# A change to a kernel

A Trainium2 kernel in Tile. Each change is traced through the code before it is run; then its result is given, and at the end why.

## The inputs

From the reference program:

~~~python
D_MODEL = 1024
BATCH = 1
SEQ = 256
DEPTH = 2
GRID_W = 64
CTX_LEN = 256
NORM_EPS = 1e-6
N_MOD = 6
RET_HEADS = 4
RET_DK = 128
RET_DV = 256
RET_QK = RET_HEADS * RET_DK
RET_V = RET_HEADS * RET_DV
RET_CHUNK = 128
ROPE_BASE = 10000.0
CONV_W = 512
CONV_K = 3
POOL_WINDOWS = (2, 4, 8, 16)
POOL_GROUPS = 4
POOL_GDIM = 128
POOL_W = POOL_GROUPS * POOL_GDIM
N_BRANCH = 3
IN_SPLITS = (RET_QK, RET_QK, RET_V, RET_V, CONV_W, CONV_W, CONV_W, POOL_W, N_BRANCH * D_MODEL)
IN_WIDTH = 2 * RET_QK + 2 * RET_V + 3 * CONV_W + POOL_W + N_BRANCH * D_MODEL
N_GROUPS = 4
EXP_PER_GROUP = 4
N_EXPERTS = N_GROUPS * EXP_PER_GROUP
TOP_K_INNER = 2
D_FF_EXPERT = 512
kernel_name = 'hybrid_retention_conv_pool_hmoe_dit'
_drawn_inputs = setup_inputs
def setup_inputs(seed: int = 0) -> dict:
    key = jax.random.key(seed)
    ks = jax.random.split(key, 26)
    f32 = jnp.float32
    def nrm(k, shape, scale):
        return jax.random.normal(k, shape, f32) * scale
    D = D_MODEL
    decay_base = jnp.log(2.0 ** jnp.arange(5, 5 + RET_HEADS, dtype=f32) - 1.0)
    return {
        'x': nrm(ks[0], (BATCH, SEQ, D), 1.0),
        'c': nrm(ks[1], (BATCH, D), 1.0),
        'ctx': nrm(ks[2], (BATCH, CTX_LEN, D), 1.0),
        'c_ctx': nrm(ks[3], (D,), 1.0),
        'w_ada': nrm(ks[4], (DEPTH, D, N_MOD * D), 0.5 * D ** -0.5),
        'b_ada': nrm(ks[5], (DEPTH, N_MOD * D), 0.02),
        'norm1': 1.0 + nrm(ks[6], (DEPTH, D), 0.05),
        'norm2': 1.0 + nrm(ks[7], (DEPTH, D), 0.05),
        'w_in': nrm(ks[8], (DEPTH, D, IN_WIDTH), D ** -0.5),
        'ret_decay': decay_base[None, None, :] + nrm(ks[9], (DEPTH, 2, RET_HEADS), 0.1),
        'conv_w': nrm(ks[10], (DEPTH, CONV_K, CONV_W), CONV_K ** -0.5),
        'pool_w': nrm(ks[11], (DEPTH, POOL_GROUPS, POOL_GDIM, POOL_GDIM), POOL_GDIM ** -0.5),
        'pool_scale': 1.0 + nrm(ks[12], (DEPTH, POOL_W), 0.1),
        'w_ret_out': nrm(ks[13], (DEPTH, RET_V, D), RET_V ** -0.5),
        'w_conv_out': nrm(ks[14], (DEPTH, CONV_W, D), CONV_W ** -0.5),
        'w_pool_out': nrm(ks[15], (DEPTH, POOL_W, D), POOL_W ** -0.5),
        'w_o': nrm(ks[16], (DEPTH, D, D), D ** -0.5),
        'w_rg': nrm(ks[17], (DEPTH, D, N_GROUPS), D ** -0.5),
        'b_rg': nrm(ks[18], (DEPTH, N_GROUPS), 0.01),
        'w_re': nrm(ks[19], (DEPTH, D, N_EXPERTS), D ** -0.5),
        'b_re': nrm(ks[20], (DEPTH, N_EXPERTS), 0.01),
        'w1': nrm(ks[21], (DEPTH, N_EXPERTS, D, D_FF_EXPERT), D ** -0.5),
        'w3': nrm(ks[22], (DEPTH, N_EXPERTS, D, D_FF_EXPERT), D ** -0.5),
        'w2': nrm(ks[23], (DEPTH, N_EXPERTS, D_FF_EXPERT, D), D_FF_EXPERT ** -0.5),
        'final_norm': 1.0 + nrm(ks[24], (D,), 0.05),
    }
def setup_inputs(seed=0):
    import zlib
    import numpy as np
    out = dict(_drawn_inputs(seed))
    spreads = {}
    factors = {'b_rg': 7.793, 'b_re': 23.523}
    for name, (base, spread) in spreads.items():
        noise = np.random.default_rng([zlib.crc32(name.encode()), seed]).standard_normal(out[name].shape)
        drawn = base * np.exp(spread * noise) if base else spread * noise
        out[name] = jnp.asarray(drawn.astype(out[name].dtype))
    for name, factor in factors.items():
        out[name] = (out[name] * factor).astype(out[name].dtype)
    return out
~~~

## The kernel

This version passes the check below. Parts that the changes do not touch are left out, as marked.

~~~python
import numpy as np
import concourse.bass as bass
import concourse.tile as tile
from concourse import mybir
F32 = mybir.dt.float32
F32R = mybir.dt.float32r
BF = mybir.dt.bfloat16
F16 = mybir.dt.float16
I32 = mybir.dt.int32
AF = mybir.ActivationFunctionType
OP = mybir.AluOpType
AX = mybir.AxisListType
PSUM = bass.MemoryType.PSUM
DRAM = bass.MemoryType.DRAM
P = 128
D = 1024
KD = D // P
S = 256
NL = 2
H = 4
FF = 512
NE = 16
EPS = 1e-6
RSCALE = float(np.float32(128.0) ** np.float32(-0.5))
WIN = (2, 4, 8, 16)
PIECES = 88
NOVF = (7, 7)
GROUPS = ((2,) * 8, (2,) * 4)
YB = (4, 2)
PRE = (2,2)
POP = (3, 3)
GTB = 5
RATE = (0.6,0.4)
RAW, SPL = 4, 4
RAWX = (10,10)
AHEAD = 1
RUN = 2
BUB = (range(22, 24), range(0))
TR = (range(20,24),range(0))
MIX = (range(8, 22), range(8, 20))
NOWSPLIT = ((), (0, 2), (0, 2), (0, 2))
V_BADA, V_N1, V_N2, V_PS, V_CW, V_BR, V_WR = 0, 96, 112, 128, 132, 144, 164
V_W = 324
C_ID, C_DC, C_FN, C_EX, C_OV, C_CV, C_SL, C_A = 0, 128, 144, 152, 168, 172, 188, 190
C_SW, C_IO, C_RC, C_RS, C_IC, C_W = 190, 318, 830, 1086, 1342, 1406
def split_tile(nc, pool, shape, src, tag, bufs):
    hi = pool.tile(shape, F32R, name=tag + "h", tag=tag + "h", bufs=bufs)
    lo = pool.tile(shape, F32R, name=tag + "l", tag=tag + "l", bufs=bufs)
    nc.scalar.copy(hi, src)
    nc.vector.tensor_sub(lo, src, hi.bitcast(F32))
    return hi, lo
def trunk(tc, io):
    nc = tc.nc
    es = []
    def pool(name, bufs=1, **kw):
        cm = tc.tile_pool(name=name, bufs=bufs, **kw)
        return cm, cm.__enter__()
    def close(cm):
        cm.__exit__(None, None, None)
    cm_c, cst = pool("const", side="right")
    cm_w, ring = pool("ring", side="right")
    cm_p, ps = pool("ps", space=PSUM)
    cm_d, dram = pool("scratch", space=DRAM)
    def mm_ps(shape, dt=F32):
        return ps.tile(shape, dt, name="mm", tag="mm", bufs=4)
    def st_ps(shape, dt=F32):
        return ps.tile(shape, dt, name="st", tag="st", bufs=2)
    def y_ps(shape, dt=F32):
        return ps.tile(shape, dt, name="yy", tag="yy", bufs=2)
    con = cst.tile([P, C_W], F32, name="con")
    vec = cst.tile([P, NL, V_W], F32, name="vec")
    pw = cst.tile([P, NL, 4, P], F32, name="pw")
    nc.sync.dma_start(con[:, :C_A], io["con"][:, :C_A])
    cv = con[:, C_CV:C_CV + 16].rearrange("p (k v) -> p k v", v=2)
    tri = cst.tile([P, 2, P], BF, name="tri")
    ident = con[:, C_ID:C_ID + P]
    swap = con[:, C_SW:C_SW + P]
    iota = con[:, C_IO:C_IO + P]
    iotan = con[:, C_IO:C_IO + 2 * S]
    ropec = con[:, C_RC:C_RC + S]
    ropes = con[:, C_RS:C_RS + S]
    invc = con[:, C_IC:C_IC + 64].rearrange("p (g c) -> p g c", g=4)
    tokid = cst.tile([P, 4], F32, name="tokid")
    def late_consts():
        nc.sync.dma_start(con[:, C_A:], io["con"][:, C_A:])
        nc.sync.dma_start(pw, io["pw"])
        nc.gpsimd.iota(tokid, pattern=[[P, 4]], base=0, channel_multiplier=1,
                       allow_small_or_imprecise_dtypes=True)
        nc.vector.tensor_scalar(tri[:, 0], iota, tokid[:, 0:1], None, op0=OP.is_gt)
        nc.vector.memset(tri[:, 1], 1.0)
    ones = cst.tile([P, 1], F32, name="ones")
    nc.vector.memset(ones, 1.0)
    neghalf = cst.tile([P, 4], F32, name="neghalf")
    nc.vector.memset(neghalf, -0.5)
    mods = [cst.tile([P, 6 * KD, 2], F32, name=f"mod{l}") for l in range(NL)]
    sc_a = [[cst.tile([P, KD, 2], F32, name=f"sca{l}{i}") for i in range(2)] for l in range(NL)]
    sv = cst.tile([P, KD, 2], F32, name="sv")
    se = cst.tile([P, KD, 2], F32, name="se")
    nc.scalar.activation(se, cv, AF.Exp, scale=-1.0)
    nc.vector.tensor_scalar(se, se, 1.0, None, op0=OP.add)
    nc.vector.reciprocal(se, se)
    nc.vector.tensor_mul(sv, cv, se)
    svr = cst.tile([P, KD, 4], F32R, name="svr")
    nc.vector.tensor_copy(svr[:, :, 0:2], sv)
    nc.vector.tensor_sub(svr[:, :, 2:4], sv, svr[:, :, 0:2].bitcast(F32))
    more = []
    turns = [0]
    def load(src):
        t = None
        if more:
            xp, n = more[-1]
            if turns[0] % (RAW + n) < n:
                t = xp.tile([P, D], F32, name="rawx", tag="rawx", bufs=n)
            turns[0] += 1
        if t is None:
            t = ring.tile([P, D], F32, name="raw", tag="raw", bufs=RAW)
        nc.sync.dma_start(t, src)
        return t
    ahead = []
    def wsplit(src):
        return split_tile(nc, ring, [P, D], ahead.pop(0) if ahead else load(src), "w", SPL)
    def mm3(out, st, mv, start, stop):
        nc.tensor.matmul(out, st[0], mv[0], start=start, stop=False)
        nc.tensor.matmul(out, st[0], mv[1], start=False, stop=False)
        nc.tensor.matmul(out, st[1], mv[0], start=False, stop=stop)
    def ada_now(g, tmp):
        n4 = 4 if NOWSPLIT[g] else 2
        p_ = mm_ps([n4, 512])
        for i in range(4):
            src = io["wada0"][g, i]
            if i in NOWSPLIT[g]:
                ops = [(svr, 4, a) for a in wsplit(src)]
            else:
                ops = [(sv, 2, load(src))]
            for k in range(2):
                kk = 2 * i + k
                for st, m, w in ops:
                    nc.tensor.matmul(p_[0:m], st[:, kk], w[:, k * 512:k * 512 + 512], start=kk == 0 and w is ops[0][2],
                                     stop=kk == KD - 1 and w is ops[-1][2], skip_group_check=True)
        r = tmp.tile([4, 512], F32, name="arow", tag="arow", bufs=2)
        nc.scalar.copy(r[0:n4], p_)
        q = st_ps([P, 4, 2])
        for c in range(4):
            nc.tensor.matmul(q[:, c], r[0:n4, c * P:(c + 1) * P], con[0:n4, C_SL:C_SL + 2], start=True, stop=True)
        n = 4 * g
        nc.vector.tensor_add(mods[0][:, n:n + 4], q, vec[:, 0, V_BADA + 2 * n:V_BADA + 2 * n + 8].rearrange(
            "p (c v) -> p c v", v=2))
    part = {}
    dones = []
    def ada(l, i):
        g, hf = divmod(i, 2)
        w = load(io["wada"][l * 48 - 16 + i]).rearrange("p (k n) -> p k n", k=4)
        if hf == 0:
            part[l] = [cst.tile([P, 256], F32, name=f"acc{v}", tag=f"acc{v}", bufs=2) for v in range(2)]
        acc = part[l]
        for v in range(2):
            for k in range(4):
                s = sv[:, 4 * hf + k, v:v + 1]
                if hf == 0 and k == 0:
                    nc.vector.tensor_scalar(acc[v], w[:, k], s, None, op0=OP.mult)
                else:
                    nc.vector.scalar_tensor_tensor(acc[v], w[:, k], s, acc[v], op0=OP.mult, op1=OP.add)
        if hf == 1:
            def done():
                q = st_ps([P, 2, 2])
                for c in range(2):
                    for v in range(2):
                        nc.tensor.matmul(q[:, c, v:v + 1], acc[v][:, c * P:(c + 1) * P], ones,
                                         start=True, stop=True)
                n = 2 * g
                nc.vector.tensor_add(mods[l][:, n:n + 2], q,
                                     vec[:, l, V_BADA + 2 * n:V_BADA + 2 * n + 4].rearrange(
                                         "p (c v) -> p c v", v=2))
            dones.append(done)
    def ada_pe(l, g, tmp):
        w = [load(io["wada"][l * 48 - 16 + 2 * g + hf]).rearrange("p (k n) -> p k n", k=4) for hf in range(2)]
        def go():
            p_ = mm_ps([2, 256])
            for k in range(KD):
                nc.tensor.matmul(p_, sv[:, k], w[k // 4][:, k % 4], start=k == 0, stop=k == KD - 1)
            r = tmp.tile([2, 256], F32, name="prow", tag="prow", bufs=2)
            nc.scalar.copy(r, p_)
            q = st_ps([P, 2, 2])
            for c in range(2):
                nc.tensor.transpose(q[:, c], r[:, c * P:(c + 1) * P], ident[0:2, 0:2])
            n = 2 * g
            nc.vector.tensor_add(mods[l][:, n:n + 2], q, vec[:, l, V_BADA + 2 * n:V_BADA + 2 * n + 4].rearrange(
                "p (c v) -> p c v", v=2))
        return go
    def ada_scale(l, i):
        v0 = (V_N1, V_N2)[i]
        nc.vector.scalar_tensor_tensor(
            sc_a[l][i], mods[l][:, (3 * i + 1) * KD:(3 * i + 2) * KD], 1.0,
            vec[:, l, v0:v0 + 16].rearrange("p (k v) -> p k v", v=2), op0=OP.add, op1=OP.mult)
    queue = []
    credit = [0.0]
    def fill(n):
        while dones:
            dones.pop(0)()
        credit[0] += n
        while credit[0] >= 1.0:
            credit[0] -= 1.0
            if queue:
                queue.pop(0)()
    def fill_all():
        while queue or dones:
            fill(1)
    def q_ada(l, groups):
        for g in groups:
            for i in range(2):
                queue.append(lambda i=2 * g + i: ada(l, i))
            if g in (7, 19):
                queue.append(lambda i=g // 12: (fill(0), ada_scale(l, i)))
    ND = 2 * S - 1
    dg = dram.tile([NL * H, 2, ND], F32, name="dg")
    dw = dram.tile([NL * H, 2, P * ND], F32, name="dw")
    def decays(tp):
        q = NL * H
        rd = con[0:q, C_DC:C_DC + 2]
        t0 = tp.tile([q, 2], F32, name="t0")
        t1 = tp.tile([q, 2], F32, name="t1")
        lg = tp.tile([q, 2], F32, name="lg")
        nc.vector.tensor_scalar(t0, rd, -1.0, None, op0=OP.mult)
        nc.vector.tensor_tensor(t0, t0, rd, op=OP.min)
        nc.scalar.activation(t1, t0, AF.Exp)
        nc.scalar.activation(t1, t1, AF.Ln, bias=1.0)
        nc.vector.tensor_scalar(t0, rd, 0.0, None, op0=OP.min)
        nc.vector.tensor_sub(lg, t0, t1)
        dl = tp.tile([q, 3, ND], F32, name="dl")
        nc.gpsimd.iota(dl[:, 0], pattern=[[1, ND]], base=1 - S, channel_multiplier=0,
                       allow_small_or_imprecise_dtypes=True)
        nc.gpsimd.tensor_scalar(dl[:, 1], dl[:, 0], 0.0, None, op0=OP.is_ge)
        nc.gpsimd.tensor_scalar(dl[:, 2], dl[:, 0], 0.0, None, op0=OP.is_le)
        ev = [tp.tile([q, 2, ND], F32, name=f"ev{i}") for i in range(2)]
        for i, sg in enumerate((1.0, -1.0)):
            nc.gpsimd.tensor_scalar(ev[i][:, 0], dl[:, 0], sg, 0.0, op0=OP.mult, op1=OP.max)
            nc.gpsimd.tensor_scalar(ev[i][:, 1], dl[:, 0], sg, float(S), op0=OP.mult, op1=OP.add)
            nc.scalar.activation(ev[i], ev[i], AF.Exp, scale=lg[:, i:i + 1])
            nc.gpsimd.tensor_tensor(ev[i][:, 0], ev[i][:, 0], dl[:, 1 + i], op=OP.mult)
        nc.gpsimd.tensor_tensor(ev[0], ev[0], ev[1], op=OP.add)
        nc.gpsimd.tensor_scalar(ev[0], ev[0], RSCALE, 0.0, op0=OP.mult, op1=OP.add)
        nc.gpsimd.dma_start(dg, ev[0])
    def spread(l, h):
        i = l * H + h
        with tc.issue_after(normed[0].ins):
            nc.scalar.dma_start(dw[i].rearrange("m (p j) -> p m j", j=ND),
                                dg[i].unsqueeze(0).to_broadcast([P, 2, ND]))
    def table(tab, l, h):
        src = dw[l * H + h, :, P - 1:P - 1 + P * (ND - 1)].rearrange("m (p j) -> p m j", j=ND - 1)
        nc.scalar.dma_start(tab, src[:, :, 0:3 * P])
    class Rms:
        def __init__(self, tmp, n):
            self.tmp, self.n, self.nt = tmp, n, n // P
            self.acc = tmp.tile([P, n], F32, name="sqa", tag="sqa", bufs=1)
        def add(self, k, x):
            if k == 0:
                nc.scalar.activation(self.acc, x, AF.Square)
                return
            sq = self.tmp.tile([P, self.n], F32, name="sq", tag="sq", bufs=2)
            nc.scalar.activation(sq, x, AF.Square)
            nc.vector.tensor_add(self.acc, self.acc, sq)
        def total(self):
            p_ = y_ps([P, 4])
            for t in range(self.nt):
                nc.tensor.matmul(p_[:, t:t + 1], self.acc[:, t * P:(t + 1) * P], ones, start=True, stop=True)
            return p_
        def column(self):
            tmp, nt = self.tmp, self.nt
            p_ = self.total()
            ms = tmp.tile([P, 4], F32, name="ms", tag="ms", bufs=1)
            nc.vector.tensor_scalar(ms[:, :nt], p_[:, :nt], 1.0 / D, EPS, op0=OP.mult, op1=OP.add)
            r = tmp.tile([P, 4], F32, name="rs", tag="rs", bufs=1)
            nc.gpsimd.tensor_tensor(r[:, :nt], ms[:, :nt], neghalf[:, :nt], op=OP.pow)
            return r
        def finish(self):
            r = self.column()
            b = st_ps([P, self.n])
            for t in range(self.nt):
                nc.tensor.transpose(b[:, t * P:(t + 1) * P], r[:, t:t + 1].to_broadcast([P, P]), ident)
            return b
    class RmsP(Rms):
        def __init__(self, tmp, work, n):
            self.tmp, self.work, self.n, self.nt = tmp, work, n, n // P
            self.acc = tmp.tile([P, 4], F32, name="sqc", tag="sqc", bufs=1)
        def add(self, k, x):
# ... lines 286 to 288 left out
            sq = self.work.tile([P, self.n], F32, name="sq", tag="sq", bufs=3)
# ... lines 290 to 294 left out
            def sums(s=self.s, k=k):
                for t in range(self.nt):
                    nc.tensor.matmul(self.p[:, t:t + 1], s[:, t * P:(t + 1) * P], ones, start=k < RUN and t == 0,
                                     stop=k == KD - 1 and t == self.nt - 1, skip_group_check=True)
# ... lines 299 to 303 left out
        def total(self):
            return self.acc
    def rstd(tmp, x, n):
        r = Rms(tmp, n)
        for k in range(KD):
            r.add(k, x[:, k])
        return r.finish()
    normed = [None]
    def mix_norm(l, tmp, hT, x, b):
        for s, n in ((0, 2),) if l < NL - 1 else ((1, 1), (0, 1)):
            for k in range(KD):
                c = slice(s * S, (s + n) * S)
                h = tmp.tile([P, n * S], F32, name="hf", tag="hf", bufs=4)
# ... lines 317 to 328 left out
    def mixers(l, xsrc, x):
        last = l == NL - 1
        N = S if last else 2 * S
# ... lines 332 to 336 left out
        def nextw(k=KD):
            while len(ready) <= AHEAD:
                i = next(piece, None)
                if i is None:
                    break
                ready.append(wsplit(io["wmix"][l, i]))
            h, lo = ready.pop(0)
            return (h.rearrange("p (k n) -> p k n", k=k), lo.rearrange("p (k n) -> p k n", k=k))
        def proj(w, act, k0, nk, lo, n, ko=0):
            p_ = mm_ps([P, n])
            for k in range(nk):
                mm3(p_, (w[0][:, k0 + k], w[1][:, k0 + k]),
                    (act[0][:, ko + k, lo:lo + n], act[1][:, ko + k, lo:lo + n]), k == 0, k == nk - 1)
            return p_
        cm_a, mixa = pool(f"mixa{l}")
        hT = [mixa.tile([P, KD, 2 * S], F32R, name=f"hT{i}") for i in range(2)]
# ... lines 353 to 356 left out
        yr = [mixb.tile([P, KD, N], F32R, name=f"yr{i}") for i in range(2)]
        yc = [mixb.tile([P, 4, N], F32R, name=f"yc{i}") for i in range(2)]
        yp = [mixb.tile([P, 4, N], F32R, name=f"yp{i}") for i in range(2)]
# ... lines 360 to 362 left out
        def unit(f, *a):
            r = f(*a)
            pos[0] += 1
            for g in side.pop(pos[0], []):
                g()
            fill(RATE[l])
            return r
        def after(d, f):
            side.setdefault(pos[0] + 1 + d, []).append(f)
        def u_qk(h, i, qk):
            lo, n = (off, N) if i == 0 else (0, 2 * S)
            p_ = proj(nextw(), hT, 0, KD, lo, n)
            o = hd.tile([P, n], F32, name="qk", tag=f"qk{i}", bufs=1)
            raw = hd.tile([P, S], F32, name="qr", tag="qr", bufs=2)
# ... lines 377 to 380 left out
            def rope():
                sw = st_ps([P, S])
                nc.tensor.matmul(sw, swap, raw, start=True, stop=True)
                t = hd.tile([P, S], F32, name="rt", tag="rt", bufs=2)
                nc.vector.tensor_mul(t, raw, ropec)
                nc.vector.tensor_mul(o[:, n - S:], sw, ropes)
                nc.vector.tensor_add(o[:, n - S:], o[:, n - S:], t)
            after(1, rope)
        def u_v(t2, wv, v):
            p_ = mm_ps([P, 2, 2 * P])
            for t in range(2):
                for k in range(KD):
                    c = slice((2 * t2 + t) * P, (2 * t2 + t + 1) * P)
                    mm3(p_[:, t], (hT[0][:, k, c], hT[1][:, k, c]),
                        (wv[k // 4][0][:, k % 4], wv[k // 4][1][:, k % 4]), k == 0, k == KD - 1)
            nc.scalar.copy(v[:, 2 * t2:2 * t2 + 2], p_)
        def u_g(e, sg):
            p_ = proj(nextw(), hT, 0, KD, off, N)
            s = hd.tile([P, N], F32, name="sg", tag=f"sg{e}", bufs=2 if last else 1)
            nc.scalar.activation(s, p_, AF.Sigmoid)
            nc.vector.tensor_mul(s, s, p_)
            sg.append(s)
        def scores(tab, qk, pr):
            q, k_ = qk
            for j in range(4):
# ... lines 406 to 408 left out
                a = hd.tile([P, n], F32, name="pr", tag=f"pr{j}", bufs=1)
# ... lines 410 to 416 left out
        def attend(h, pr, v, sg):
            yn = hd.tile([P, nt, 2 * P], F32, name="yn", tag="yn", bufs=1)
            st = hd.tile([P, nt, 6], F32, name="bs", tag="bs", bufs=2)
            mv = hd.tile([P, nt, 2], F32, name="mv", tag="mv", bufs=2)
# ... lines 421 to 433 left out
            ve = hd.tile([P, 2, nt], F32, name="ve", tag="ve", bufs=2)
# ... lines 435 to 439 left out
            def turn():
                for e in range(2):
                    p_ = st_ps([P, N])
                    for t in range(nt):
                        nc.tensor.transpose(p_[:, t * P:(t + 1) * P], yn[:, t, e * P:(e + 1) * P], ident)
                    f = hd.tile([P, N], F32, name="yf", tag="f", bufs=2)
                    nc.vector.tensor_mul(f, p_, sg[e])
                    c = 2 * h + e
                    nc.scalar.copy(yr[0][:, c], f)
                    nc.vector.tensor_sub(yr[1][:, c], f, yr[0][:, c].bitcast(F32))
            after(2, turn)
        for h in range(H):
            tab = hd.tile([P, 2, 384], F32, name="tab", tag="tab", bufs=1)
# ... lines 453 to 465 left out
            v = hd.tile([P, 4, 2 * P], F32, name="v", tag="v", bufs=1)
# ... lines 467 to 478 left out
        def u_conv(j, i, c):
            p_ = proj(nextw(), hT, 0, KD, off, N)
            if i == 0:
                cs = hd.tile([P, nst, S], F32, name="cs", tag="cs", bufs=1)
                nc.scalar.copy(cs.rearrange("p a c -> p (a c)"), p_)
                c.append(cs)
            elif i == 1:
                u = hd.tile([P, nst, S + 2], F32, name="u", tag="u", bufs=1)
# ... lines 487 to 494 left out
            else:
                f = hd.tile([P, N], F32, name="f", tag="f", bufs=2)
# ... lines 497 to 499 left out
        def u_pool(j):
            win = WIN[j]
            W = S + 16
            pu = proj(nextw(), hT, 0, KD, off, N)
            b = [hd.tile([P, nst, W], F32, name=f"b{i}", tag=f"b{i}", bufs=1) for i in range(3 if win > 2 else 2)]
# ... lines 505 to 515 left out
            f = hd.tile([P, nst, S], F32, name="pf", tag="f", bufs=2)
# ... lines 517 to 521 left out
            def mix():
                p_ = st_ps([P, N])
                nc.tensor.matmul(p_, pw[:, l, j],
                                 f.rearrange("p a c -> p (a c)"), start=True, stop=True)
                sc = vec[:, l, V_PS + j:V_PS + j + 1]
                nc.scalar.activation(yp[0][:, j], p_, AF.Copy, scale=sc)
                nc.vector.scalar_tensor_tensor(yp[1][:, j], p_, sc, yp[0][:, j].bitcast(F32),
                                               op0=OP.mult, op1=OP.subtract)
# ... lines 530 to 541 left out
        mT = [mp.tile([P, KD, N], F32R, name=f"mT{i}") for i in range(2)]
        cm_h, gp = pool(f"gate{l}")
        for n in range(KD):
            acc = None
            for br in range(3):
                p_ = proj(nextw(), hT, 0, KD, off, N)
                s = gp.tile([P, N], F32, name="sig", tag=f"sig{br}", bufs=1)
                nc.scalar.activation(s, p_, AF.Sigmoid)
                fill(RATE[l])
                if br == 0:
                    o_ = proj(nextw(), yr, 0, KD, 0, N)
# ... lines 553 to 557 left out
                if br == 1:
                    fill(RATE[l])
                nc.vector.tensor_mul(s, s, o_)
                if acc is not None:
# ... lines 562 to 568 left out
        if x is None:
# ... lines 570 to 572 left out
            x["t"] = xp.tile([P, KD, 2 * S], F32, name="xT")
# ... lines 574 to 581 left out
        aw = tmp.tile([P, nst, KD, 20], F32, name="aw")
        brow = tmp.tile([P, nst, D], F32, name="brow")
        lb = tmp.tile([P, nst, 20], F32, name="lb")
# ... lines 585 to 601 left out
        xs = tmp.tile([P, nt, D], F32, name="xs")
        def chunk(n):
# ... lines 604 to 609 left out
            xa = tmp.tile([P, N], F32, name="xa", tag="xa", bufs=2)
# ... lines 611 to 622 left out
        for n in range(KD):
            p_ = proj(nextw(), mT, 0, KD, 0, N)
            more.append((rx, RAWX[l]))
            while len(early) < min(RAWX[l], PRE[l] * (n + 1)):
                early.append(load(io["wmoe"][(l,) + order[len(early)]]))
            more.pop()
# ... lines 629 to 637 left out
        x["ada"] = [ada_pe(l, g, mo) for g in BUB[l]]
        more.append((rx, RAWX[l]))
        ahead.extend(early)
        x.update(rms=rms, lp=lp, lb=lb, xs=xs, brow=brow)
# ... lines 642 to 644 left out
    def members(l, u):
        return [u, u + NE // 2] if l == NL - 1 else [u]
    def experts(l):
        return [e for u in range(NE // len(members(l, 0))) for e in members(l, u)]
    def moe(l, xd):
        xt = xd["t"]
        last = l == NL - 1
        N = S if last else 2 * S
# ... lines 653 to 655 left out
        NM = len(members(l, 0))
        NU = NE // NM
        x = xt[:, :, off:]
        mo, tmp, gx = xd["mo"], xd["tmp"], xd["gx"]
        h2d = dram.tile([N, D], F32, name=f"h2d{l}")
        exc = [mo.tile([P, nt, NE], F32, name=f"exc{j}") for j in range(2)]
        tw = [mo.tile([P, nt, 3], F32, name=f"tw{j}") for j in range(2)]
        rj = [mo.tile([P, nt], F32, name=f"rj{j}") for j in range(2)]
        cnt = mo.tile([P, NE], F32, name="cnt")
        slot = mo.tile([P, 3, NU], F32, name="slot")
        idx = mo.tile([P, NU], I32, name="idx")
        wsl = mo.tile([P, NU], F32, name="wsl")
        capt = [mo.tile([P, nt], F32, name=f"capt{j}") for j in range(2)]
        own_ = mo.tile([P, 2, NU], F32, name="own_")
        cap = mo.tile([P, NE], F32, name="cap")
        ovs = mo.tile([P, 8, 3], F32, name="ovs")
        tbl = mo.tile([1, 8], I32, name="tbl")
        r_ = xd["rms"].column()
        lg_ = tmp.tile([P, nt, 20], F32, name="lgt")
# ... lines 675 to 683 left out
        def tt(shape, name):
            return tmp.tile(shape, F32, name=name)
        prio = con[:, C_OV:C_OV + 4]
        def first_max(src, name):
            m = tt([P, nt], name + "m")
            nc.vector.tensor_reduce(m, src, axis=AX.X, op=OP.max)
            o = tt([P, nt, 4], name + "o")
            nc.vector.tensor_tensor(o, src, m.unsqueeze(2).to_broadcast([P, nt, 4]), op=OP.is_equal)
            nc.vector.tensor_tensor(o, o, prio.unsqueeze(1).to_broadcast([P, nt, 4]), op=OP.mult)
            f = tt([P, nt], name + "f")
            nc.vector.tensor_reduce(f, o, axis=AX.X, op=OP.max)
            nc.vector.tensor_tensor(o, o, f.unsqueeze(2).to_broadcast([P, nt, 4]), op=OP.is_equal)
            return m, o
# ... lines 697 to 707 left out
        mb = tmp.tile([P, nt, NE], BF, name="mb")
# ... lines 709 to 718 left out
        def of_choice(out, j, v):
            r = tmp.tile([P, nt, NE], F32, name="rr", tag="rr", bufs=2)
            nc.vector.tensor_tensor(r, v, exc[j], op=OP.mult)
            nc.vector.tensor_reduce(out, r, axis=AX.X, op=OP.add)
# ... lines 723 to 726 left out
        if NM == 2:
            lim = tmp.tile([P, NE], F32, name="lim")
            pos = tmp.tile([P, nt, NE], F32, name="pos")
            fits = tmp.tile([P, nt, NE], F32, name="fits")
# ... lines 731 to 737 left out
            pj = [tmp.tile([P, nt], F32, name=f"pj{j}") for j in range(2)]
# ... lines 739 to 741 left out
        def places(pl, num, r):
            sl = [pl.tile([P, nt, P], F32R, name=f"sl{j}") for j in range(2)]
            for j in range(2):
                for t in range(nt):
                    nc.vector.tensor_scalar(sl[j][:, t], num, r[j][:, t:t + 1], None, op0=OP.is_equal)
            return sl
        def slots(sl, movs, n):
            p_ = y_ps([P, n])
            terms = [(j, t, m) for m in movs for j in range(2) for t in range(nt)]
            for i, (j, t, m) in enumerate(terms):
                nc.tensor.matmul(p_, sl[j][:, t], m(j, t), start=i == 0, stop=i == len(terms) - 1)
            return p_
        def main_slots(sl, i):
            return slots(sl, [lambda j, t, m=m: mov[j][:, t, i, m * NU:m * NU + NU] for m in range(NM)], NU)
        mov = [tmp.tile([P, nt, 3, NE], F32R, name=f"mov{j}") for j in range(2)]
        def fill_mov(i):
            for j in range(2):
                nc.vector.tensor_tensor(mov[j][:, :, i], exc[j], tw[j][:, :, i:i + 1].to_broadcast([P, nt, NE]),
                                        op=OP.mult)
# ... lines 761 to 780 left out
        for j, w in enumerate((w1, w2)):
            hi = tmp.tile([P, nt], F32R, name="wh", tag="wh", bufs=2)
# ... lines 783 to 791 left out
        if NM == 2:
# ... lines 793 to 796 left out
            used = tmp.tile([P, NU], F32, name="used")
# ... lines 798 to 804 left out
        def gather(ix, xf):
            g = gx.tile([P, D], F32, name="g", tag="g", bufs=1)
            nc.gpsimd.indirect_dma_start(out=g, out_offset=None, in_=h2d,
                                         in_offset=bass.IndirectOffsetOnAxis(ap=ix, axis=0))
            X = [gx.tile([P, KD, P], F32R, name=f"X{i}", tag=f"X{i}", bufs=2) for i in range(2)]
            def turn_x():
                for f2 in range(2):
                    p_ = st_ps([P, 4, P])
                    for f in range(4):
                        nc.tensor.transpose(p_[:, f], g[:, (4 * f2 + f) * P:(4 * f2 + f + 1) * P], ident)
                    c = slice(4 * f2, 4 * f2 + 4)
                    nc.scalar.copy(X[0][:, c], p_)
                    nc.vector.tensor_sub(X[1][:, c], p_, X[0][:, c].bitcast(F32))
            GT = gx.tile([P, N], F32R, name="GT", tag="GT", bufs=GTB)
            nc.gpsimd.tensor_scalar(GT, iotan[:, :N], xf, None, op0=OP.is_equal)
            return X, GT, turn_x
        def hidden(src, m, X):
            p_ = mm_ps([P, FF])
            for q in range(4):
                w = wsplit(src(4 * m + q))
                w = [a.rearrange("p (k n) -> p k n", k=2) for a in w]
                for k in range(2):
                    kk = 2 * q + k
                    mm3(p_, (X[0][:, kk], X[1][:, kk]), (w[0][:, k], w[1][:, k]), kk == 0, kk == KD - 1)
                step()
            return p_
        def gated(h1, h3, mine=None):
            a = ex_.tile([P, FF], F32, name="a", tag="a", bufs=1)
            nc.scalar.activation(a, h1, AF.Silu)
            if mine is None:
                nc.vector.tensor_mul(a, a, h3)
            else:
                nc.vector.scalar_tensor_tensor(a, a, mine, h3, op0=OP.mult, op1=OP.mult)
            return a
        def turn(a):
            p_ = st_ps([P, 4, P])
            for f in range(4):
                nc.tensor.transpose(p_[:, f], a[:, f * P:(f + 1) * P], ident)
            return split_tile(nc, ex_, [P, 4, P], p_, "aT", 1)
        def down(yp_, src, aT, ws, first=True, final=True, halves=False):
            if final:
                y = [ex_.tile([P, D], F32R, name=f"y{i}", tag=f"y{i}", bufs=YB[l]) for i in range(2)]
            def out(n):
                c = slice(n * 512, n * 512 + 512)
                nc.scalar.activation(y[0][:, c], yp_[n], AF.Copy, scale=ws)
                nc.vector.scalar_tensor_tensor(y[1][:, c], yp_[n], ws, y[0][:, c].bitcast(F32),
                                               op0=OP.mult, op1=OP.subtract)
            def piece(f, w, n):
                c = slice(n * 512, n * 512 + 512)
                mm3(yp_[n], (aT[0][:, f], aT[1][:, f]), (w[0][:, c], w[1][:, c]), first and f == 0, final and f == 3)
# ... lines 855 to 889 left out
        def step():
            calls[0] += 1
            if between and (calls[0] % POP[l] == 0 or calls[0] > 12 * (NE - 1)):
                between.pop(0)()
        def overflow_table():
            e16 = con[:, C_EX:C_EX + 16]
            over = [ex_.tile([P, nt], F32, name=f"over{j}") for j in range(2)]
# ... lines 897 to 905 left out
            nq = ex_.tile([P, 3, NE], F32, name="nq")
            for q in range(3):
                nc.vector.tensor_scalar(nq[:, q], cnt, float(P * q), None, op0=OP.is_gt)
            no = ex_.tile([P, NE], F32, name="no")
            nc.vector.tensor_add(no, nq[:, 0], nq[:, 1])
            nc.vector.tensor_add(no, no, nq[:, 2])
            run = [ex_.tile([P, NE], F32, name=f"run{i}") for i in range(2)]
# ... lines 913 to 918 left out
            base = ex_.tile([P, NE], F32, name="base")
            nc.vector.tensor_sub(base, run[i], no)
            bio = iota[:, :8].unsqueeze(2).to_broadcast([P, 8, NE])
            own = ex_.tile([P, 8, NE], F32, name="own")
            own2 = ex_.tile([P, 8, NE], F32, name="own2")
# ... lines 924 to 927 left out
            eb = ex_.tile([P, 8], F32, name="eb")
# ... lines 929 to 932 left out
            for j in range(2):
                q = ex_.tile([P, 3, nt], F32, name=f"oq{j}")
                for i in range(3):
                    nc.vector.tensor_scalar(q[:, i], over[j], P * i - 0.5, None, op0=OP.is_gt)
                qs = ex_.tile([P, nt], F32, name=f"oqs{j}")
                nc.vector.tensor_add(qs, q[:, 0], q[:, 1])
                nc.vector.tensor_add(qs, qs, q[:, 2])
                r = ex_.tile([P, nt], F32, name=f"or{j}")
# ... lines 941 to 943 left out
                eb_ = ex_.tile([P, nt, NE], F32, name="eb_", tag="eb_", bufs=1)
                nc.vector.tensor_tensor(eb_, exc[j], base.unsqueeze(1).to_broadcast([P, nt, NE]), op=OP.mult)
                b = ex_.tile([P, nt], F32, name="ob", tag="ob", bufs=2)
# ... lines 947 to 950 left out
                ob = ex_.tile([P, nt, 8], F32, name="ohb", tag="ohb", bufs=2)
                nc.vector.tensor_tensor(ob, iota[:, :8].unsqueeze(1).to_broadcast([P, nt, 8]),
                                        b.unsqueeze(2).to_broadcast([P, nt, 8]), op=OP.is_equal)
                m_ = ex_.tile([P, nt, 8, 3], F32R, name=f"om{j}")
# ... lines 955 to 960 left out
        def block(u):
            return gather(idx[:, u:u + 1], slot[:, 0, u:u + 1])
        def source(e):
            return lambda i: io["wmoe"][l, e, i]
# ... lines 965 to 972 left out
        for i, (u, m, e) in enumerate(seq):
# ... lines 974 to 994 left out
            if i == 1:
                overflow_table()
        go = [] if last else [ada_pe(1, g, mo) for g in TR[0]]
        after = RmsP(xd["fin"], ex_, N)
        for f_ in scatter(group, after):
# ... lines 1000 to 1003 left out
        with tc.For_i(0, r) as it:
            ev = nc.sync.value_load(tbl[:, bass.ds(it + 1, 1)], min_val=0, max_val=NE - 1)
            cur = ex_.tile([P, 3], F32, name="cur", tag="cur", bufs=1)
            nc.vector.tensor_copy(cur, ovs[:, bass.ds(it, 1)].rearrange("p a c -> p (a c)"))
            ci = ex_.tile([P, 1], I32, name="ci", tag="ci", bufs=1)
            nc.vector.tensor_copy(ci, cur[:, 0:1])
            cw = ex_.tile([P, 1], F32, name="cw", tag="cw", bufs=1)
# ... lines 1011 to 1024 left out
    def src0(tmp, hT):
        x = tmp.tile([P, KD, 2 * S], F32, name="x0")
        nc.sync.dma_start(vec, io["vec"])
        decays(tmp)
        more.append((tmp, RAWX[0]))
        ada_now(0, tmp)
        nc.sync.dma_start(x, io["xT"])
# ... lines 1032 to 1039 left out
        mix_norm(0, tmp, hT, x, None)
        q_ada(0, MIX[0])
        q_ada(1, range(8))
    x = mixers(0, src0, None)
    rms1 = moe(0, x)
    def src1(tmp, hT):
        more.append((tmp, 8))
        go = [ada_pe(1, g, tmp) for g in TR[1]]
        more.pop()
        mix_norm(1, tmp, hT, x["t"], rms1.finish())
        for f in go:
            f()
        q_ada(1, MIX[1])
    mixers(1, src1, x)
    rms2 = moe(1, x)
# ... lines 1055 to 1057 left out
    for k4 in range(0, KD, 4):
        o = tmp.tile([P, 4, S], F32, name="o", tag="o", bufs=2)
# ... lines 1060 to 1067 left out
def _cols(v):
    return np.swapaxes(v.reshape(v.shape[:-1] + (-1, P)), -1, -2)
def _fm(w):
    k, n = w.shape[-2:]
    w = w.reshape(w.shape[:-2] + (k // P, P, n // P, P))
    m = w.ndim
    w = np.transpose(w, tuple(range(m - 4)) + (m - 2, m - 3, m - 4, m - 1))
    return w.reshape(w.shape[:-2] + (k,))
def _layout(i):
# ... lines 1077 to 1086 left out
    def two(v):
        return np.repeat(np.transpose(_cols(v), (1, 0, 2)), 2, axis=-1)
# ... lines 1089 to 1125 left out
    col = np.tile(np.arange(64, dtype=f), rows)
# ... lines 1127 to 1137 left out
    con[0:4, C_SL:C_SL + 2] = np.tile(np.eye(2, dtype=f), (2, 1))
# ... lines 1139 to 1143 left out
def kernel(**inputs):
# ... lines 1145 to 1148 left out
    for name, v in _layout(inputs).items():
        arrays[f"in_{name}_dram"] = v
        io[name] = nc.dram_tensor(f"in_{name}_dram", v.shape, mybir.dt.from_np(v.dtype), kind="ExternalInput").ap()
    io["out"] = nc.dram_tensor("out_0_dram", (P, KD, S), F32, kind="ExternalOutput").ap()
# ... lines 1153 to 1158 left out
~~~

## The check

Each version is built for the chip and then run in the instruction-level simulator with its race detector on. The run must end, and the outputs must be finite and agree with the reference within bounds. A version can fail by a data race, a semaphore race, a deadlock, NaN or inf, wrong values, a read of memory that it has not written, or a refusal by the build. The simulator fills memory that was never written with NaN and refuses most reads of bytes that still belong to an earlier tile. Tile gives a tile its slot at its first write; tiles of one tag take their slots in the order in which the code first writes them, while other ready work may be reordered; a deadlock over slots is found when the kernel is built.

## Change 1, to the kernel above

~~~diff
--- before.py
+++ after.py
@@ -27,17 +27,17 @@
 NOVF = (7, 7)
 GROUPS = ((2,) * 8, (2,) * 4)
 YB = (4, 2)
-PRE = (2,2)
+PRE = (2,3)
 POP = (3, 3)
 GTB = 5
-RATE = (0.6,0.4)
+RATE = (0.6,0.5)
 RAW, SPL = 4, 4
-RAWX = (10,10)
+RAWX = (10, 12)
 AHEAD = 1
 RUN = 2
 BUB = (range(22, 24), range(0))
-TR = (range(20,24),range(0))
-MIX = (range(8, 22), range(8, 20))
+TR = (range(20,24),range(8,12))
+MIX = (range(8, 22), range(12,20))
 NOWSPLIT = ((), (0, 2), (0, 2), (0, 2))
 V_BADA, V_N1, V_N2, V_PS, V_CW, V_BR, V_WR = 0, 96, 112, 128, 132, 144, 164
 V_W = 324
~~~

### Trace

1. The diff has one hunk, all layer-1 constants.
- `PRE[1]` 2→3: the pace of the `early` loads in `mixers`, pool `rx`, tag `rawx`.
- `RATE[1]` 0.4→0.5: the credit in `fill`, hence when `ada` loads enter tag `raw`.
- `RAWX[1]` 10→12: `bufs` of `rawx` in `rx`, and the rotation in `load`.
- `TR[1]` empty→8..11: `ada_pe(1, g, tmp)` now runs in `src1`. It touches `rawx` and `prow` in `tmp`, `raw`, PSUM tags `mm` and `st`, and `mods[1]`.
- `MIX[1]` 8..19→12..19: four groups leave the `ada` queue.

2. Is every column of `mods[1]` still written? Groups 0..7 come from `q_ada(1, range(8))`, 8..11 from `TR[1]`, 12..19 from `MIX[1]`, 20..23 from `TR[0]`. With `n = 2 * g`, groups 8..11 write columns 16..23, and the total is 48 = `6 * KD`. The `wada` index `l * 48 - 16 + 2 * g + hf` runs 48..55, equal to 32 + i in `ada` for i = 16..23. Group 19 stays in `MIX[1]`, so `if g in (7, 19)` still queues `ada_scale(1, 1)`, which reads columns 32..39, groups 16..19. Coverage is complete.

3. Does `mix_norm` read the new columns before `go` writes them? `ada_scale(1, 0)` reads columns 8..15, and the shift before them is columns 0..7, all from groups 0..7. Columns 16..23 are written by `for f in go: f()` before `src1` returns, earlier in trace order than through the queue. The body of `mix_norm` is left out.

4. Are the operands of `go` legal? `p_ = mm_ps([2, 256])` is 1 KiB, inside one bank. It has `start=k == 0` over k = 0..7, with `w[k // 4][:, k % 4]` a [128, 256] fp32 slice. `r` is written whole by `nc.scalar.copy(r, p_)`. Both transposes write disjoint fp32 columns of `q` and nothing accumulates there. The add has one PSUM input. No rule is broken.

5. Can the eight new loads deadlock on slots? They are traced before `mix_norm`, their readers after it. With `more.append((tmp, 8))` the test is `turns[0] % 12 < 8`. Eight consecutive turns put between 4 and 8 tiles in `rawx` (8 bufs) and at most 4 in `raw` (`RAW` = 4). Starting at residue 0 gives 8 and 0; residue 4 or 8 gives 4 and 4. In the worst case all four `raw` slots are held until `go`. The printed `src1` has no `load` between the list and `for f in go`, and `q_ada` only queues closures. `go` needs `mm`, `st` and `prow` slots; `b` from `rms1.finish()` holds one of two `st` slots until `mix_norm` ends, which needs no `raw` in its printed lines. Whether `mixers` splits weights before calling `xsrc` lies in lines 332 to 336 and 353 to 356, left out; a split tile releases its raw tile anyway.

6. Can the longer `early` list deadlock? The bound `min(12, 3 * (n + 1))` gives 3, 6, 9, 12, 12 for n = 0..4 and 12 at n = 7. The test is `turns[0] % 16 < 12`. Twelve of the `early` turns are consecutive, since `more.pop()` precedes the next `nextw`. Up to 4 of them land in `raw`, and stay unread until `ahead.pop(0)` in `moe`.

7. That matters: `nextw` on later trips calls `wsplit`, which calls `load` with `more` empty, so it needs a `raw` slot. Any start residue from 4 to 15 mod 16 puts all of 12..15 in the window: start 4 covers 4..15, start 12 covers 12..23, but start 13 covers 13..24, which is only three. So the set is 4..12, nine residues of sixteen. With `AHEAD = 1`, `nextw` at trip n loads piece n+1, through trip 6. All early loads are placed by trip 3, so trips 4..6 would find no free `raw` slot: a cycle, found at build.

8. What is the residue? In the old code the window was 10 of 14, done by trip 4, with loads still at trips 5 and 6; it passes, so that start avoided holding four. `turns[0]` advances only while `more` is non-empty, and some of the pops and any reset are in lines left out. Without a reset, the new start would be the old count plus 8 from `src1`, taken mod 16. A count from printed lines: `ada_now` 16 loads if four groups run under `more`, early 10, `moe(0)` 192 − 10 + 8, and more unseen. Without a reset, and with those 16 loads alone before it, layer 0's window at 16 mod 14 = 2 would cover 2..11, holding two, consistent with passing. The layer-1 total cannot be formed.

9. Space: `rawx` in `tmp` is new in layer 1, up to 8 × 4 KiB plus 2 KiB of `prow`; layer 0's `tmp` carries 10 × 4 KiB plus 16 KiB of `x0`, though layer 1 also keeps the 16 KiB `xT`. `rx` grows 8 KiB where N = 256 halves `yr`, `yc`, `yp`, `mT`. No total can be formed.

10. `RATE` 0.5 over 17 queue items drains faster than 0.4 over 25, so `ada_scale(1, 1)` is traced earlier, behind its `fill(0)`.

11. No fault is certain. First in rank is the possible `raw` starvation of step 7, which rests on an unseen count; space comes second. The riskiest new access, the held loads in `src1`, is closed by `more.append((tmp, 8))` and `for f in go`. The forecast is a pass, with a build deadlock the main alternative.

Verdict before the run: it passes the check (chance of passing: 57 in 100).

### Result

The version passed the check.

## Why change 1 passed

A near version read memory that it had not written, or went out of bounds:

~~~text
RuntimeError: Attempt to read data for sbuf tensor mod1_77 (id: 14) accessed memory that's uninitialized
~~~

From that version to this one:

~~~diff
--- before.py
+++ after.py
@@ -37,5 +37,5 @@
 RUN = 2
 BUB = (range(22, 24), range(0))
-TR = (range(20,24),range(8,10))
+TR = (range(20,24),range(8,12))
 MIX = (range(8, 22), range(12,20))
 NOWSPLIT = ((), (0, 2), (0, 2), (0, 2))
~~~

The change moves groups 8..11 of the layer-1 modulation from the `ada` queue to `ada_pe`. It holds because every group keeps exactly one writer. From the code: `q_ada(1, range(8))` gives 0..7, `TR[1]` 8..11, `MIX[1]` 12..19, `TR[0]` 20..23. In `ada_pe`, `n = 2 * g` and `nc.vector.tensor_add(mods[l][:, n:n + 2], q, ...)` write columns 16..23 for 8..11. All 48 columns, `6 * KD`, are covered.

The deciding line is `TR = (range(20,24),range(8,12))`, whose end meets the start of `range(12,20)` in `MIX`. The near version has `range(8,10)`, so groups 10 and 11, columns 20..23 of `mods[1]`, have no writer. The message names `mod1_77`, the tile of `name=f"mod{l}"`, as read while uninitialized. It does not name the reader; likely it is the gate on columns 16..23 in the left-out lines of `mixers`. The earlier kernel wrote those columns through `range(8, 20)` in `MIX`.

The rule, no read of unwritten bytes, comes from the check and the message. On a chip such a read would likely take stale SBUF contents (not run). The possible `raw` starvation is absent here: the build found no slot deadlock.

The trace in hindsight. The forecast was right. Step 2 decided it, by counting writers for all 48 columns.

Step 6 holds on the printed lines: `more.pop()` precedes the next `nextw`, and `load` advances `turns[0]` only while `more` is non-empty. Step 7 is false in "4 to 15"; it corrected this to 4..12, which recounts as nine residues. Step 8's "16 mod 14 = 2" rested on a guess that all four `ada_now` groups load while `more` is non-empty.

Steps 3, 5, 8 and 9 rested on left-out lines. The pass settles the `raw` starvation of step 7 and the space doubt of step 9 for this build.

To carry over. When a change moves ranges of groups between producers that fill one tile (`TR`, `MIX`, `q_ada`), list the ranges end to end, turn them into columns, and confirm that every column has a writer traced before its reader.
